# Gated short-convolution branch of the conv mixer: where the three-tap sum ends up before it is multiplied by its gate

A Trainium2 kernel in Tile, reviewed for correctness before it was run.

## The reference

~~~python
import jax, jax.numpy as jnp
from jax import lax
import numpy as np
D_MODEL = 1024
BATCH = 1
SEQ = 256
DEPTH = 2
D_CONV_A = 512
CONV_A_WIDTH = 3
D_CONV_B = 512
CONV_B_WIDTH = 31
N_HEADS = 16
HEAD_DIM = 64
D_ATTN = N_HEADS * HEAD_DIM
BLOCK_Q = 128
N_GROUPS = 4
EXPERTS_PER_GROUP = 8
N_EXPERTS = N_GROUPS * EXPERTS_PER_GROUP
TOP_K = 2
D_EXPERT = 512
ROW_CHUNK = 256
LN_EPS = 1e-5
DEEPNORM_ALPHA = (2 * DEPTH) ** 0.25
DEEPNORM_BETA = (8 * DEPTH) ** -0.25
N_EVEN = (DEPTH + 1) // 2
N_ODD = DEPTH // 2
D_IN_EVEN = 3 * D_CONV_A + 2 * D_CONV_B
D_MIX_EVEN = D_CONV_A + D_CONV_B
kernel_name = "hybrid_conv_stickbreak_hmoe_deepnorm"
def layer_norm(x, g, b):
    xf = x.astype(jnp.float32)
    mu = jnp.mean(xf, axis=-1, keepdims=True)
    var = jnp.mean(jnp.square(xf - mu), axis=-1, keepdims=True)
    y = (xf - mu) * lax.rsqrt(var + LN_EPS)
    return (y * g + b).astype(x.dtype)
def causal_depthwise_conv(x, w):
    k = w.shape[0]
    return lax.conv_general_dilated(
        x, w[:, None, :].astype(x.dtype), window_strides=(1,), padding=[(k - 1, 0)],
        dimension_numbers=("NWC", "WIO", "NWC"), feature_group_count=x.shape[-1])
def conv_mixers(x, w_in, conv_a, conv_b_w, conv_b_bias, norm_b_g, norm_b_b, w_out):
    u = jnp.einsum("bsd,de->bse", x, w_in)
    a_b, a_c, a_v, b_val, b_gate = jnp.split(
        u, [D_CONV_A, 2 * D_CONV_A, 3 * D_CONV_A, 3 * D_CONV_A + D_CONV_B], axis=-1)
    y_a = a_b * causal_depthwise_conv(a_c * a_v, conv_a)
    g = b_val * jax.nn.sigmoid(b_gate)
    g = causal_depthwise_conv(g, conv_b_w) + conv_b_bias
    y_b = jax.nn.silu(layer_norm(g, norm_b_g, norm_b_b))
    return jnp.einsum("bse,ed->bsd", jnp.concatenate([y_a, y_b], axis=-1), w_out)
def stick_breaking_attention(x, w_qkv, w_o):
    b, s, _ = x.shape
    qkv = jnp.einsum("bsd,de->bse", x, w_qkv).reshape(b, s, 3, N_HEADS, HEAD_DIM)
    q = qkv[:, :, 0].transpose(0, 2, 1, 3)
    k = qkv[:, :, 1].transpose(0, 2, 1, 3)
    v = qkv[:, :, 2].transpose(0, 2, 1, 3)
    scale = HEAD_DIM ** -0.5
    outs = []
    for blk in range(s // BLOCK_Q):
        q0 = blk * BLOCK_Q
        kv_len = q0 + BLOCK_Q
        qb = q[:, :, q0:kv_len]
        kb = k[:, :, :kv_len]
        vb = v[:, :, :kv_len]
        z = jnp.einsum("bhqd,bhkd->bhqk", qb, kb,
                       preferred_element_type=jnp.float32) * scale
        t_idx = q0 + jnp.arange(BLOCK_Q)[:, None]
        s_idx = jnp.arange(kv_len)[None, :]
        causal = s_idx < t_idx
        log_keep = jnp.where(causal, jax.nn.log_sigmoid(-z), 0.0)
        later = lax.cumsum(log_keep, axis=3, reverse=True) - log_keep
        a = jnp.where(causal, jnp.exp(jax.nn.log_sigmoid(z) + later), 0.0)
        outs.append(jnp.einsum("bhqk,bhkd->bhqd", a.astype(vb.dtype), vb))
    o = jnp.concatenate(outs, axis=2).transpose(0, 2, 1, 3).reshape(b, s, D_ATTN)
    return jnp.einsum("bse,ed->bsd", o, w_o)
def hierarchical_moe(x, rg_w, rg_b, re_w, re_b, w_up, w_down):
    b, s, d = x.shape
    h = x.reshape(-1, d)
    t = h.shape[0]
    g_logits = jnp.matmul(h, rg_w).astype(jnp.float32) + rg_b
    grp = jnp.argmax(g_logits, axis=-1)
    g_gate = jnp.take_along_axis(jax.nn.softmax(g_logits, axis=-1), grp[:, None], axis=-1)
    e_logits = (jnp.matmul(h, re_w).astype(jnp.float32) + re_b).reshape(t, N_GROUPS, EXPERTS_PER_GROUP)
    e_logits = jnp.take_along_axis(e_logits, grp[:, None, None], axis=1)[:, 0]
    top_val, top_idx = lax.top_k(e_logits, TOP_K)
    weights = (g_gate * jax.nn.softmax(top_val, axis=-1)).reshape(-1)
    ids = (grp[:, None] * EXPERTS_PER_GROUP + top_idx).reshape(-1).astype(jnp.int32)
    n_assign = t * TOP_K
    order = jnp.argsort(ids)
    sorted_ids = ids[order]
    tok = order // TOP_K
    sizes = jnp.bincount(ids, length=N_EXPERTS)
    padded = (sizes + ROW_CHUNK - 1) // ROW_CHUNK * ROW_CHUNK
    pad_end = jnp.cumsum(padded)
    pad_start = pad_end - padded
    start = jnp.cumsum(sizes) - sizes
    dest = pad_start[sorted_ids] + jnp.arange(n_assign) - start[sorted_ids]
    n_chunks = -(-n_assign // ROW_CHUNK) + N_EXPERTS
    rows = jnp.zeros((n_chunks * ROW_CHUNK, d), h.dtype).at[dest].set(h[tok])
    chunk_expert = jnp.minimum(
        jnp.searchsorted(pad_end, jnp.arange(n_chunks) * ROW_CHUNK, side="right"), N_EXPERTS - 1)
    def expert_chunk(args):
        xc, e = args
        gate, up = jnp.split(jnp.matmul(xc, w_up[e]), 2, axis=-1)
        return jnp.matmul(jax.nn.silu(gate) * up, w_down[e])
    y_rows = lax.map(expert_chunk, (rows.reshape(n_chunks, ROW_CHUNK, d), chunk_expert))
    y = y_rows.reshape(-1, d)[dest] * weights[order][:, None].astype(h.dtype)
    out = jnp.zeros((t, d), h.dtype).at[tok].add(y)
    return out.reshape(b, s, d)
def setup_inputs(seed: int = 0) -> dict:
    key = jax.random.key(seed)
    ks = jax.random.split(key, 24)
    nrm = jax.random.normal
    f32 = jnp.float32
    x = nrm(ks[0], (BATCH, SEQ, D_MODEL), f32)
    even_w_in = nrm(ks[1], (N_EVEN, D_MODEL, D_IN_EVEN), f32) * D_MODEL ** -0.5
    even_conv_a = nrm(ks[2], (N_EVEN, CONV_A_WIDTH, D_CONV_A), f32) * CONV_A_WIDTH ** -0.5
    even_conv_b_w = nrm(ks[3], (N_EVEN, CONV_B_WIDTH, D_CONV_B), f32) * CONV_B_WIDTH ** -0.5
    even_conv_b_bias = nrm(ks[4], (N_EVEN, D_CONV_B), f32) * 0.02
    even_norm_b_g = 1.0 + 0.1 * nrm(ks[5], (N_EVEN, D_CONV_B), f32)
    even_norm_b_b = 0.02 * nrm(ks[6], (N_EVEN, D_CONV_B), f32)
    even_w_out = nrm(ks[7], (N_EVEN, D_MIX_EVEN, D_MODEL), f32) * (D_MIX_EVEN ** -0.5 * DEEPNORM_BETA)
    v_scale = jnp.concatenate([jnp.ones((2 * D_ATTN,), f32), jnp.full((D_ATTN,), DEEPNORM_BETA, f32)])
    odd_w_qkv = nrm(ks[8], (N_ODD, D_MODEL, 3 * D_ATTN), f32) * D_MODEL ** -0.5 * v_scale
    odd_w_o = nrm(ks[9], (N_ODD, D_ATTN, D_MODEL), f32) * (D_ATTN ** -0.5 * DEEPNORM_BETA)
    ln_mix_g = 1.0 + 0.1 * nrm(ks[10], (DEPTH, D_MODEL), f32)
    ln_mix_b = 0.02 * nrm(ks[11], (DEPTH, D_MODEL), f32)
    ln_ffn_g = 1.0 + 0.1 * nrm(ks[12], (DEPTH, D_MODEL), f32)
    ln_ffn_b = 0.02 * nrm(ks[13], (DEPTH, D_MODEL), f32)
    router_group_w = nrm(ks[14], (DEPTH, D_MODEL, N_GROUPS), f32) * D_MODEL ** -0.5
    router_group_b = 0.01 * nrm(ks[15], (DEPTH, N_GROUPS), f32)
    router_expert_w = nrm(ks[16], (DEPTH, D_MODEL, N_EXPERTS), f32) * D_MODEL ** -0.5
    router_expert_b = 0.01 * nrm(ks[17], (DEPTH, N_EXPERTS), f32)
    expert_w_up = nrm(ks[18], (DEPTH, N_EXPERTS, D_MODEL, 2 * D_EXPERT), f32) * D_MODEL ** -0.5
    expert_w_down = nrm(ks[19], (DEPTH, N_EXPERTS, D_EXPERT, D_MODEL), f32) * (D_EXPERT ** -0.5 * DEEPNORM_BETA)
    return {"x": x, "even_w_in": even_w_in, "even_conv_a": even_conv_a,
            "even_conv_b_w": even_conv_b_w, "even_conv_b_bias": even_conv_b_bias,
            "even_norm_b_g": even_norm_b_g, "even_norm_b_b": even_norm_b_b,
            "even_w_out": even_w_out, "odd_w_qkv": odd_w_qkv, "odd_w_o": odd_w_o,
            "ln_mix_g": ln_mix_g, "ln_mix_b": ln_mix_b, "ln_ffn_g": ln_ffn_g, "ln_ffn_b": ln_ffn_b,
            "router_group_w": router_group_w, "router_group_b": router_group_b,
            "router_expert_w": router_expert_w, "router_expert_b": router_expert_b,
            "expert_w_up": expert_w_up, "expert_w_down": expert_w_down}
def reference(x, even_w_in, even_conv_a, even_conv_b_w, even_conv_b_bias, even_norm_b_g,
              even_norm_b_b, even_w_out, odd_w_qkv, odd_w_o, ln_mix_g, ln_mix_b, ln_ffn_g,
              ln_ffn_b, router_group_w, router_group_b, router_expert_w, router_expert_b,
              expert_w_up, expert_w_down):
    for layer in range(DEPTH):
        i = layer // 2
        if layer % 2 == 0:
            mix = conv_mixers(x, even_w_in[i], even_conv_a[i], even_conv_b_w[i],
                              even_conv_b_bias[i], even_norm_b_g[i], even_norm_b_b[i],
                              even_w_out[i])
        else:
            mix = stick_breaking_attention(x, odd_w_qkv[i], odd_w_o[i])
        x = layer_norm(DEEPNORM_ALPHA * x + mix, ln_mix_g[layer], ln_mix_b[layer])
        ffn = hierarchical_moe(x, router_group_w[layer], router_group_b[layer],
                               router_expert_w[layer], router_expert_b[layer],
                               expert_w_up[layer], expert_w_down[layer])
        x = layer_norm(DEEPNORM_ALPHA * x + ffn, ln_ffn_g[layer], ln_ffn_b[layer])
    return x
_drawn_inputs = setup_inputs
def setup_inputs(seed=0):
    import zlib
    import numpy as np
    out = dict(_drawn_inputs(seed))
    spreads = {}
    factors = {'even_conv_b_bias': 5.441,
     'even_norm_b_b': 8.0,
     'router_group_b': 34.405,
     'router_expert_b': 8.0}
    for name, (base, spread) in spreads.items():
        noise = np.random.default_rng([zlib.crc32(name.encode()), seed]).standard_normal(out[name].shape)
        drawn = base * np.exp(spread * noise) if base else spread * noise
        out[name] = __import__('jax').numpy.asarray(drawn.astype(out[name].dtype))
    for name, factor in factors.items():
        out[name] = (out[name] * factor).astype(out[name].dtype)
    return out
~~~

## The kernel before

This version passed the check below.

Parts that the change does not touch are left out, as marked.

~~~python
import math
from collections import deque
from contextlib import ExitStack
import concourse.bass as bass
import concourse.tile as tile
from concourse import mybir
from concourse._compat import with_exitstack
F32 = mybir.dt.float32
BF = mybir.dt.bfloat16
I32 = mybir.dt.int32
U32 = mybir.dt.uint32
F32R = mybir.dt.float32r
AF = mybir.ActivationFunctionType
OP = mybir.AluOpType
AX = mybir.AxisListType
SLOTS = 64
RING = 25
NEG = -1.0e30
class Ring:
    def __init__(self, nc, pool, n):
        self.nc, self.pool = nc, pool
        self.idle, self.reserved = n, 0
        self.plan, self.held, self.floor = deque(), {}, 0
    def tile(self, name, dt=F32):
        assert self.idle > 0, name
        self.idle -= 1
        return self.pool.tile([128, 2048], dt, tag="slot", name=name)
# ... lines 28 to 32 left out
    def pump(self):
        while self.plan:
# ... lines 35 to 38 left out
            for key, src in zip(keys, srcs):
                self.held[key] = self.tile("w_" + "_".join(map(str, key))).rearrange("p (k c) -> p k c", k=src.shape[1])
# ... lines 41 to 46 left out
    def take(self, name, dt=F32):
        assert self.reserved > 0, name
        self.reserved -= 1
        return self.tile(name, dt)
# ... lines 51 to 64 left out
def tile_trunk(ctx: ExitStack, tc: tile.TileContext, x_in, xT_in, w_in, w_out, w_qkv, w_o, prm_in, par_in, w_up, w_dn,
               out):
    nc = tc.nc
    T, V, S, G = nc.tensor, nc.vector, nc.scalar, nc.gpsimd
    D, SEQ = 1024, 256
    E, FE, NG = 32, 512, 4
    KD = D // 128
    ALPHA = 4.0 ** 0.25
    EPS = 1e-5
    cst = ctx.enter_context(tc.tile_pool(name="cst", bufs=1))
    psp = ctx.enter_context(tc.tile_pool(name="psp", bufs=1, space=bass.MemoryType.PSUM))
    ctx.enter_context(tc.manual_schedule())
    bank = [psp.tile([128, 512], F32, name=f"bank{i}") for i in range(8)]
    ring = Ring(nc, ctx.enter_context(tc.tile_pool(name="ring", bufs=RING)), RING)
    xs = cst.tile([128, 2, D], F32, name="xs")
# ... lines 80 to 83 left out
    jp, prm = t3[:, 1672:1800].bitcast(I32), t3[:, 1032:1308]
    pT, nrow = prm[:, 0:148].rearrange("p (t c) -> p t c", t=4), prm[:, 148:276]
    par = cst.tile([128, 744], F32, name="par")
    rw = par[:, 0:576].rearrange("p (l k c) -> p l k c", l=2, k=KD)
# ... lines 88 to 110 left out
    CONV = [(nm, i) for g in (("bg", "bv"), ("ac", "av", "ab")) for i in range(2) for nm in g]
# ... lines 112 to 118 left out
    QKV = [(x[0], int(x[1])) for x in ("v0", "v1", "q0", "k0", "q1", "k1", "v2", "v3", "q2", "k2", "q3", "k3")]
# ... lines 120 to 126 left out
    zero = cst.tile([128, 1], BF, name="zero")
    V.memset(zero, 0.0)
    zeros = [zero.to_broadcast([128, n]) for n in (128, 512)]
    ident = cst.tile([128, 128], F32, name="ident")
    V.tensor_scalar(ident, jp, 0.0, None, op0=OP.is_equal)
    identb = cst.tile([128, 128], BF, name="identb")
    V.tensor_scalar(identb, jp, 0.0, None, op0=OP.is_equal)
    trib = cst.tile([128, 128], BF, name="trib")
    V.tensor_scalar(trib, jp, 0.0, None, op0=OP.is_gt)
    ones = cst.tile([128, 1], BF, name="ones")
    V.memset(ones, 1.0)
    onesb = ones.to_broadcast([128, 128])
    maskb = cst.tile([128, 128], BF, name="maskb")
    V.tensor_scalar(maskb, jp, 0.0, NEG, op0=OP.is_le, op1=OP.mult)
    ntri = cst.tile([128, 128], F32R, name="ntri")
    V.tensor_scalar(ntri, jp, 0.0, -1.0, op0=OP.is_le, op1=OP.mult)
    none = cst.tile([128, 1], F32R, name="none")
    V.tensor_scalar(none, jp[:, 0:1], 0.0, -1.0, op0=OP.mult, op1=OP.add)
    nones = none.to_broadcast([128, 128])
    cm = cst.tile([128, 4], F32, name="cm")
# ... lines 147 to 149 left out
    gbr = cst.tile([128, 128], F32R, name="gbr")
    pick = cst.tile([128, 64], F32R, name="pick")
# ... lines 152 to 155 left out
    num = cst.tile([128, SLOTS + 1], F32, name="num")
    G.iota(num, pattern=[[1, SLOTS + 1]], base=0, channel_multiplier=0, allow_small_or_imprecise_dtypes=True)
    eid, slotid = num[:, 0:32], num[:, 1:SLOTS + 1]
    prio = cst.tile([128, 4], F32, name="prio")
    G.iota(prio, pattern=[[-1, 4]], base=4, channel_multiplier=0, allow_small_or_imprecise_dtypes=True)
    def evac(i, dst, src):
        if i % 2:
            S.activation(dst, src, AF.Copy)
        else:
            V.tensor_copy(dst, src)
# ... lines 166 to 168 left out
    def split(src, h, l, lo=None):
        S.activation(h, src, AF.Copy)
        (lo or V).tensor_tensor(l, src, h.bitcast(F32), op=OP.subtract)
    def turn_rows(n, b, col, xx, xv):
# ... lines 173 to 187 left out
        def high(q):
# ... lines 189 to 191 left out
            else:
                S.activation(h, v, AF.Copy)
        def low(q):
            v, h, l = parts[q]
            V.tensor_tensor(l, v, h.bitcast(F32), op=OP.subtract)
        return turn, gain, high, low
    class Split:
        def __init__(self, keys, lo=None, depth=2):
            self.todo, self.parts, self.lo, self.depth = deque(keys), {}, lo or {}, depth
        def halves(self):
            key = self.todo.popleft()
            w, n = ring[key], ring[key].shape[1] // 2
            self.parts[key] = hl = [ring.take(f"w{i}", F32R).rearrange("p (k c) -> p k c", k=2 * n) for i in range(2)]
            def half(i):
                c = slice(i * n, i * n + n)
                lo = self.lo.get(key, self.lo.get(key[0]))
                split(w[:, c], hl[0][:, c], hl[1][:, c], lo[i] if isinstance(lo, tuple) else lo)
                if i:
                    ring.free(key)
            return [lambda i=i: half(i) for i in range(2)]
        def ahead(self):
            while self.todo and len(self.parts) < self.depth:
                for half in self.halves():
                    half()
        def __getitem__(self, key):
            self.ahead()
            return self.parts[key]
        def drop(self, key):
            del self.parts[key]
            (ring.give if self.todo else ring.release)(2)
    def mm3(o, a, b, first, last):
        T.matmul(o, a[0], b[0], start=first, stop=False, skip_group_check=True)
        T.matmul(o, a[0], b[1], start=False, stop=False, skip_group_check=True)
        T.matmul(o, a[1], b[0], start=False, stop=last, skip_group_check=True)
    def mm3_sum(o, w, x, ks, first, last, swap=False):
        for i, (p, q) in enumerate(((0, 0), (0, 1), (1, 0))):
            for k in ks:
                a, b = w(p, k), x(q, k)
                if swap:
                    a, b = b, a
                T.matmul(o, a, b, start=first and i == 0 and k == ks[0],
                         stop=last and i == 2 and k == ks[-1], skip_group_check=True)
    def table(name):
        S.preload_act_table_set(name)
    st = cst.tile([128, 2, 2, 6], F32, name="st")
    mv = cst.tile([128, 2, 2], F32, name="mv")
    lt = cst.tile([128, 2, 4], F32, name="lt")
    def norm_rows():
        S.activation(gbr, nrow, AF.Copy)
        G.tensor_tensor(gbr[64:128], nrow[64:128], gbr[64:128].bitcast(F32), op=OP.subtract)
    def router_weights_by_gain():
        for l in range(2):
            bk = bank[2 + l][0:1, 256:292]
            for k in range(KD):
                T.matmul(bk, rowP[:, k, 2 + l:3 + l], rw[:, l, k, :], start=(k == 0), stop=False)
            T.matmul(bk, cm[0:1, 1:2], rb[:, l, :], start=False, stop=True)
            S.activation(rb[:, l, :], bk, AF.Copy)
            G.tensor_tensor(rw[:, l], rw[:, l], rowP[:, :, l:l + 1].to_broadcast([128, KD, 36]), op=OP.mult)
    def row_bcast(banks, i, kinds=(0, 1), between=lambda j: None):
        for j, (kind, h) in enumerate((kind, h) for kind in kinds for h in range(2)):
            between(j)
            for q in range(4):
                r = 16 * (2 * (i // 2) + kind) + 8 * (i % 2) + 4 * h + q
                T.matmul(bank[banks[j]][:, q * 128:(q + 1) * 128], pick[:, r:r + 1].to_broadcast([128, 128]), gbr,
                         start=(q == 0), stop=(q == 3), skip_group_check=True)
    def add_residual(acc):
        for b in range(2):
            for h in range(2):
                T.matmul(bank[acc[b][h]], aident, xs[:, b, h * 512:(h + 1) * 512], start=True, stop=False,
                         skip_group_check=True)
    def seed_residual(bk, b, h, pairs=False):
        T.matmul(bank[bk], *zeros, start=True, stop=False, skip_group_check=True)
        o, x = bank[bk], xs[:, b, h * 512:(h + 1) * 512]
        V.tensor_scalar(by2(o) if pairs else o, as2(x) if pairs else x, ALPHA, None, op0=OP.mult)
    def norm_steps(acc, nt, b, pairs=False):
        v, t, r, m = (lt[:, b, i:i + 1] for i in range(4))
        def var():
            V.bn_aggr(mv[:, b, :], st[:, b])
            S.activation(t, mv[:, b, 1:2], AF.Ln, bias=cm[:, 2:3])
            S.activation(r, t, AF.Exp, scale=-0.5, bias=cm[:, 3:4])
            V.tensor_scalar(v, mv[:, b, 1:2], -1.0, -EPS, op0=OP.mult, op1=OP.add)
        def root():
            V.scalar_tensor_tensor(t, r, v, r, op0=OP.mult, op1=OP.mult)
            V.scalar_tensor_tensor(r, t, 3.0 * 0.5 ** (2.0 / 3.0), r, op0=OP.add, op1=OP.mult)
            V.tensor_scalar(m, mv[:, b, 0:1], r, -1.0, op0=OP.mult, op1=OP.mult)
        def res():
            o, x = zip(*((as2(nt[:, b, h * 512:h * 512 + 512]), by2(bank[acc[b][h]])) if pairs else
                         (nt[:, b, h * 512:h * 512 + 512], bank[acc[b][h]]) for h in range(2)))
            V.tensor_scalar(o[0], x[0], mv[:, b, 0:1], r, op0=OP.subtract, op1=OP.mult)
            S.activation(o[1], x[1], AF.Identity, scale=r, bias=m)
        return [lambda h=h: V.bn_stats(st[:, b, h, :], bank[acc[b][h]]) for h in range(2)] + [var, root, res]
    def scale_shift(gb, pairs=False):
        for i, op in enumerate((OP.mult, OP.add)):
            for b in range(2):
                for h in range(2):
                    x = xs[:, b, h * 512:(h + 1) * 512]
                    g = bank[gb[2 * i + h]]
                    x, g = (as2(x), by2(g)) if pairs else (x, g)
                    V.tensor_tensor(x, x, g, op=op)
    def mixer_conv():
        t1, t2 = (ring.take(f"t{i}") for i in range(2))
        gpad = t1[:, 0:1144].rearrange("p (t c) -> p t c", t=4)
        rs, nt, tm = (t1[:, 1144 + i * 256:1400 + i * 256] for i in range(3))
        cv = t2[:, 0:1024].rearrange("p (t c) -> p t c", t=4)
        sg = t2[:, 1024:2048].rearrange("p (t c) -> p t c", t=4)
        apad = t3[:, 0:1032].rearrange("p (t c) -> p t c", t=4)
        sga = [bank[6 + t // 2][:, t % 2 * 256:t % 2 * 256 + 256] for t in range(4)]
        sq = t1[:, 0:1024].rearrange("p (t c) -> p t c", t=4)
        tms = [tm, nt, cv[:, 3]]
        acc = [bank[t % 2][:, t // 2 * 256:t // 2 * 256 + 256] for t in range(4)]
        V.memset(gpad[:, :, 0:30], 0.0)
        V.memset(apad[:, :, 0:2], 0.0)
        xh, xl = (ring.take(n, F32R).rearrange("p (k c) -> p k c", k=KD) for n in ("xh", "xl"))
        xx = (xh, xl)
        order = deque([2, 3, 4, 5] * 5)
        def ubank():
            return bank[order.popleft()][:, 0:256]
        def u_sum(bk, w, t, ks):
            mm3_sum(bk, lambda p, k: w[p][:, k, (t % 2) * 128:(t % 2) * 128 + 128], lambda p, k: xx[p][:, k], ks,
                    ks[0] == 0, ks[-1] == KD - 1)
        def u_tile(nm, t):
            w = ws[nm, t // 2]
            bk = ubank()
            for h in range(2):
                u_sum(bk, w, t, range(4 * h, 4 * h + 4))
            if t % 2:
                ws.drop((nm, t // 2))
            return bk
        conv, pool, POOL = deque(), deque(), range(16, 31)
        def taps(n):
            for _ in range(min(n, len(conv))):
                t, j, last = conv.popleft()
                g, p, o = gpad[:, t], pT[:, t], cv[:, t] if last else acc[t]
                if j == 31:
                    V.tensor_tensor(o, acc[t], rs, op=OP.add)
                else:
                    V.scalar_tensor_tensor(o, g[:, j:j + 256], p[:, j:j + 1], acc[t], op0=OP.mult, op1=OP.add)
        def pool_taps(n):
            for _ in range(min(n, len(pool))):
                t, j = pool.popleft()
                g, p = gpad[:, t], pT[:, t]
                if j == POOL[0]:
                    S.activation(rs, g[:, j:j + 256], AF.Copy, scale=p[:, j:j + 1])
                else:
                    m = tms[j % 3]
                    S.activation(m, g[:, j:j + 256], AF.Copy, scale=p[:, j:j + 1])
                    G.tensor_tensor(rs, rs, m, op=OP.add)
        first = ("bg", 0)
        w = ring[first]
        hl = [ring.take(f"w{i}", F32R).rearrange("p (k c) -> p k c", k=KD) for i in range(2)]
        bks = [ubank(), ubank()]
        warm(16, 0)
        for h in range(2):
            for j in (2 * h, 2 * h + 1):
                c = slice(2 * j, 2 * j + 2)
                split(xT[:, c], xh[:, c], xl[:, c])
            c = slice(4 * h, 4 * h + 4)
            split(w[:, c], hl[0][:, c], hl[1][:, c])
            for t in range(2):
                u_sum(bks[t], hl, t, range(4 * h, 4 * h + 4))
        ring.free(first)
        ring.release(1)
        ws = Split(CONV[1:] + [("wout", 2), ("wout", 3)],
                   {("bv", 1): G, "ac": G, "av": G, "ab": G, "wout": G}, 3)
        ws.parts[first] = hl
        ws.ahead()
        ws.drop(first)
        for i in range(2):
            ts = (2 * i, 2 * i + 1)
            for t in ts:
                S.activation(sg[:, t], bks[t % 2] if i == 0 else u_tile("bg", t), AF.Sigmoid)
                taps(9)
            for t in ts:
                V.tensor_tensor(gpad[:, t, 30:286], u_tile("bv", t), sg[:, t], op=OP.mult)
                S.activation(acc[t], gpad[:, t, 0:256], AF.Identity, scale=pT[:, t, 0:1], bias=pT[:, t, 34:35])
                taps(6)
            if i == 0:
                conv.extend((t, j, j == 30) for j in range(1, 31) for t in (0, 1))
            else:
                conv.extend((t, j, j == 30) for j in range(1, 31) for t in (2, 3) if t == 2 or j < POOL[0])
                pool.extend((3, j) for j in POOL)
        table("natural_log_exp_and_others")
        y = ring.take("y", F32R).rearrange("p (h k c) -> p h k c", h=2, k=4)
        yh, yl = y[:, 0], y[:, 1]
        for i in range(2):
            ts = (2 * i, 2 * i + 1)
            if i == 0:
                norm_rows()
            for t in ts:
                S.activation(apad[:, t, 2:258], u_tile("ac", t), AF.Copy)
                taps(6)
                pool_taps(2 * i)
            for t in ts:
                a = apad[:, t, 2:258]
                V.tensor_tensor(a, u_tile("av", t), a, op=OP.mult)
                taps(6)
                pool_taps(2)
            if i == 1:
                router_weights_by_gain()
            for t in ts:
                S.activation(sga[t], apad[:, t, 0:256], AF.Copy, scale=pT[:, t, 31:32])
            for j in (1, 2):
                for t in ts:
                    V.scalar_tensor_tensor(sga[t], apad[:, t, j:j + 256], pT[:, t, 31 + j:32 + j], sga[t],
                                           op0=OP.mult, op1=OP.add)
            for t in ts:
                S.activation(sg[:, t], sga[t], AF.Copy)
                V.tensor_tensor(sg[:, t], u_tile("ab", t), sg[:, t], op=OP.mult)
                taps(6)
                pool_taps(2)
        pool_taps(100)
        ring.release(3)
        conv.append((3, 31, True))
        taps(1000)
        for j in range(4):
            T.matmul(bank[4 + j], *zeros, start=True, stop=False, skip_group_check=True)
            S.activation(bank[4 + j], xs[:, j // 2, j % 2 * 512:j % 2 * 512 + 512], AF.Copy, scale=ALPHA)
        def mix_a(k, blks=(0, 1), halves=(0, 1)):
            w = ring["wout", k // 2]
            for b in blks:
                for h in halves:
                    T.matmul(bank[4 + 2 * b + h], sg[:, k, b * 128:(b + 1) * 128], w[:, k % 2, h * 512:(h + 1) * 512],
                             start=False, stop=False, skip_group_check=True)
        def mix_b(k, b):
            w = ws["wout", 2 + k // 2]
            for h in range(2):
                mm3(bank[4 + 2 * b + h], [p[:, k, b * 128:(b + 1) * 128] for p in (yh, yl)],
                    [p[:, k % 2, h * 512:(h + 1) * 512] for p in w], False, k == 3)
        mu, var = bank[2][:, 0:256], bank[3][:, 0:256]
        def mean(t):
            T.matmul(mu, cmean, cv[:, t], start=(t == 0), stop=(t == 3))
        mix_a(0)
        mix_a(1)
        ring.free(("wout", 0))
        mean(0)
        mean(1)
        mix_a(2, (0,))
        mean(2)
        mean(3)
        for t in range(4):
            V.tensor_tensor(cv[:, t], cv[:, t], mu, op=OP.subtract)
            S.activation(sq[:, t], cv[:, t], AF.Square)
        mix_a(2, (1,))
        for t in range(4):
            T.matmul(var, cmean, sq[:, t], start=(t == 0), stop=(t == 3))
        V.tensor_scalar(tm, var, EPS, None, op0=OP.add)
        S.activation(rs, tm, AF.Ln)
        S.activation(rs, rs, AF.Exp, scale=-0.5)
        table("silu_and_others")
        V.scalar_tensor_tensor(nt, rs, -0.5, tm, op0=OP.mult, op1=OP.mult)
        V.tensor_tensor(nt, nt, rs, op=OP.mult)
        V.scalar_tensor_tensor(rs, nt, 1.5, rs, op0=OP.add, op1=OP.mult)
        for t in range(4):
            V.tensor_tensor(cv[:, t], cv[:, t], rs, op=OP.mult)
            S.activation(cv[:, t], cv[:, t], AF.Silu, scale=pT[:, t, 35:36], bias=pT[:, t, 36:37])
        for t in range(4):
            V.tensor_copy(yh[:, t], cv[:, t])
            V.tensor_tensor(yl[:, t], cv[:, t], yh[:, t].bitcast(F32), op=OP.subtract)
        table("natural_log_exp_and_others")
        row_bcast([0, 1, 2, 3], 0, (0, 1), lambda i: mix_a(3, (i // 2,), (i % 2,)))
        ring.free(("wout", 1))
        ws["wout", 3]
        for b in range(2):
            for k in range(4):
                mix_b(k, b)
        ws.drop(("wout", 2))
        ws.drop(("wout", 3))
        ring.give(3)
    def mixer_attn(acc, ws):
        n = xs
        xx = [ring.take(c, F32R).rearrange("p (k c) -> p k c", k=KD) for c in ("xh", "xl")]
        xv = ring.take("xv").rearrange("p (k c) -> p k c", k=KD)
        vv = ring.take("v").rearrange("p (b c) -> p b c", b=2)
        order = deque([0, 1, 2, 3, 2, 3] + [4, 5, 6, 7] * 8)
        def pbank():
            return bank[order.popleft()][:, 0:256]
        def v_tile(i, b):
            w = ws.parts["v", i]
            bk = pbank()
            for h in range(2):
                mm3_sum(bk, lambda p, k: w[p][:, k], lambda p, k: xx[p][:, k, b * 128:(b + 1) * 128],
                        range(4 * h, 4 * h + 4), h == 0, h == 1, True)
            if b:
                ws.drop(("v", i))
            evac(b, vv[:, b, i * 256:(i + 1) * 256], bk)
        n0, n1 = (norm_steps(acc, n, b) for b in range(2))
        turn0, gain0, high0, low0 = turn_rows(n, 0, 4, xx, xv)
        turn1, gain1, high1, low1 = turn_rows(n, 1, 4, xx, xv)
        v0, v1 = ws.halves(), ws.halves()
        for f in n0[:3] + n1[:1] + v0[:1] + n0[3:] + v0[1:] + n1[1:2] + [turn0]:
            f()
        warm(9, 4, True)
        gain0(0)
        gain0(1)
        high0(0)
        n1[2]()
        high0(1)
        low0(0)
        low0(1)
        v1[0]()
        n1[3]()
        n1[4]()
        v1[1]()
        v_tile(0, 0)
        turn1()
        gain1(0)
        gain1(1)
        high1(0)
        low1(0)
        high1(1)
        low1(1)
        ws.depth = 3
        ws.ahead()
        ring.give(1)
        ws.depth = 4
        ws.ahead()
        v_tile(1, 0)
        v_tile(0, 1)
        v_tile(1, 1)
        ws.depth = 2
        scale_shift([4, 5, 6, 7])
        qs, kk = (ring.take(n, F32R).rearrange("p (t h c) -> p t h c", t=4, h=2) for n in ("q", "k"))
        spa, hl = ring.take("spa"), ring.take("sphl", F32R)
        sp, aT = (spa[:, i * 768:(i + 1) * 768].rearrange("p (h c) -> p h c", h=2) for i in range(2))
        sph, spl = (hl[:, i * 768:(i + 1) * 768].rearrange("p (h c) -> p h c", h=2) for i in range(2))
        kl = hl[:, 1536:2048].rearrange("p (t c) -> p t c", t=2)
        rows = [slice(hh * 64, hh * 64 + 64) for hh in range(2)]
        o_hl = []
        def qk_tile(nm, t):
            key = (nm, t // 2)
            w = ws.parts[key]
            bk = pbank()
            for k in range(KD):
                mm3(bk, [p[:, k, (t % 2) * 128:(t % 2) * 128 + 128] for p in w], [p[:, k] for p in xx],
                    k == 0, k == KD - 1)
            if t % 2:
                ws.drop(key)
            x = (qs if nm == "q" else kk)[:, t % 4]
            for hh, r in enumerate(rows):
                S.activation(x[r, hh], bk[r], AF.Copy, scale=0.125 if nm == "q" else 1.0)
            for hh, r in enumerate(rows):
                o, h = x[rows[1 - hh], hh], x[r, hh]
                if nm == "q":
                    V.scalar_tensor_tensor(o, bk[r], 0.125, h.bitcast(F32), op0=OP.mult, op1=OP.subtract)
                else:
                    V.tensor_tensor(kl[r, t % 2], bk[r], h.bitcast(F32), op=OP.subtract)
                    V.tensor_copy(o, h)
        def s1(t):
            zz = [bank[2 * (t % 2) + hh] for hh in range(2)]
            for c0, c1, k0 in ((0, 256, 0), (256, 384, 128)):
                for hh in range(2):
                    r, q = rows[hh], qs[:, t % 4, hh, k0:256]
                    T.matmul(zz[hh][:, c0:c1], kk[:, t % 4, hh, k0:k0 + 128], q, start=(c0 == 0), stop=False,
                             skip_group_check=True)
                    T.matmul(zz[hh][:, c0:c1], kl[r, t % 2, k0:k0 + 128], q[r], start=False, stop=False,
                             skip_group_check=True)
            for hh in range(2):
                for c in (0, 256):
                    T.matmul(zz[hh][:, c:c + 128], identb, maskb, start=False, stop=False, skip_group_check=True)
            for hh in range(2):
                S.activation(sp[:, hh], zz[hh][:, 0:384], AF.Abs)
            S.activation(sp, sp, AF.Exp, scale=-1.0)
            S.activation(sp, sp, AF.Ln, bias=1.0)
            for hh in range(2):
                V.scalar_tensor_tensor(sp[:, hh], zz[hh][:, 0:384], 0.0, sp[:, hh], op0=OP.max, op1=OP.add)
            V.tensor_copy(sph, sp)
            V.tensor_tensor(spl, sp, sph.bitcast(F32), op=OP.subtract)
            if t != 5:
                ws.ahead()
        def s2(t):
            zz = [bank[2 * (t % 2) + hh] for hh in range(2)]
            for hh in range(2):
                for p in (sph, spl):
                    T.matmul(zz[hh][:, 0:384], ntri, p[:, hh], start=False, stop=False, skip_group_check=True)
                    T.matmul(zz[hh][:, 128:256], nones, p[:, hh, 256:384], start=False, stop=(p is spl),
                             skip_group_check=True)
                S.activation(aT[:, hh], zz[hh][:, 0:384], AF.Exp)
        def s3(t):
            o = pbank() if t < 5 else bank[2 * (t % 2)][:, 0:256]
            for c0, c1, b in ((0, 256, 0), (128, 256, 1)):
                for hh in range(2):
                    c = (2 * t + hh) * 64
                    T.matmul(o[hh * 64:hh * 64 + 64, c0:c1], vv[:, b, c:c + 64],
                             aT[:, hh, 256 * b:256 * b + c1 - c0], start=(b == 0), stop=(b == 1),
                             skip_group_check=True)
            if not o_hl:
                o_hl.extend(ring.take(c, F32R).rearrange("p (k c) -> p k c", k=KD) for c in ("oh", "ol"))
            split(o, o_hl[0][:, t], o_hl[1][:, t])
        def wo(t, blks=(0, 1)):
            w = ws.parts["wo", t // 2]
            for b in blks:
                for h in range(2):
                    mm3(bank[4 + 2 * b + h], [p[:, t, b * 128:(b + 1) * 128] for p in o_hl],
                        [p[:, t % 2, h * 512:(h + 1) * 512] for p in w], False, t == KD - 1)
        q, k = (lambda t: qk_tile("q", t)), (lambda t: qk_tile("k", t))
        v = lambda i: (v_tile(i // 2, i % 2))
        a = lambda _: ws.ahead()
        for step in ((q, 0), (q, 1), (a, 0), (k, 0), (k, 1), (s1, 0), (q, 2), (q, 3), (s2, 0),
                     (s1, 1), (k, 2), (s3, 0), (k, 3), (s2, 1), (s1, 2), (v, 4), (s3, 1), (v, 5), (s2, 2), (s1, 3),
                     (v, 6), (s3, 2), (v, 7), (s2, 3), (a, 0), (q, 4), (s3, 3), (q, 5), (a, 0), (k, 4), (k, 5), (s1, 4),
                     (q, 6), (q, 7), (s2, 4), (s1, 5), (k, 6), (a, 0), (s3, 4), (k, 7), (s2, 5)):
            step[0](step[1])
        for j in range(4):
            seed_residual(4 + j, j // 2, j % 2)
        s1(6)
        ring.release(2)
        s3(5)
# ... lines 599 to 620 left out
    lm = cst.tile([128, 2, 32], F32, name="lm")
    sm = cst.tile([128, 6, 2], F32, name="sm")
    g4 = cst.tile([128, 2, 2, 4], F32, name="g4")
    t8 = cst.tile([128, 2, 8], F32, name="t8")
    i8 = cst.tile([128, 2, 8], U32, name="i8")
    A12 = cst.tile([128, 2, 2, 32], BF, name="A12")
    Ab = cst.tile([128, 2, 32], BF, name="Ab")
    W = cst.tile([128, 2, 32], F32, name="W")
    posm = cst.tile([128, 2, 32], F32, name="posm")
    cnt = cst.tile([128, 32], F32, name="cnt")
    ext = cst.tile([128, 32], F32, name="ext")
    exs = cst.tile([128, 1], F32, name="exs")
    exi = cst.tile([128, 1], I32, name="exi")
    P = cst.tile([128, 2, 2, 2 * SLOTS], BF, name="P")
    x3 = cst.tile([128, 2, D], BF, name="x3")
    W3 = cst.tile([128, 3, 2, 32], BF, name="W3")
    CT = [cst.tile([128, 256], F32R, name=f"CT{i}") for i in range(2)]
    ws_slot = cst.tile([128, 2], F32, name="ws_slot")
# ... lines 639 to 756 left out
    def split_rows(c, i):
# ... lines 758 to 760 left out
        if i == 0:
            S.activation(x1[:, b, c], x, AF.Copy)
        elif i == 1:
            G.tensor_tensor(x, x, x1[:, b, c], op=OP.subtract)
            S.activation(x2[:, b, c], x, AF.Copy)
        else:
            V.tensor_tensor(x3[:, b, c], x, x2[:, b, c], op=OP.subtract)
# ... lines 768 to 818 left out
    def h_out(first=False):
        hs = [m["hs"][first][:, 4 * h:4 * h + 4].rearrange("p (i k) c -> p i k c", k=2) for h in range(2)]
        evac(int(first), hs[0], by2(bank[4]))
        S.activation(hs[1], by2(bank[5]), AF.Copy)
    def swiglu(first=False):
        hs = m["hs"][first]
# ... lines 825 to 834 left out
    def y_out(i):
        w, (yh, yl) = ws_slot[:, i:i + 1], m["y"]
        for h in range(2):
            c = slice(h * 512, h * 512 + 512)
            S.activation(yh[:, c], bank[6 + h], AF.Copy, scale=w)
            V.scalar_tensor_tensor(yl[:, c], bank[6 + h], w, yh[:, c].bitcast(F32), op0=OP.mult, op1=OP.subtract)
    def combine(i, hs=range(2), last=False, l=0):
# ... lines 842 to 845 left out
    oc = cst.tile([128, 1], F32, name="oc")
# ... lines 847 to 849 left out
    ef = cst.tile([128, 2], F32, name="ef")
    ei = cst.tile([128, 1], I32, name="ei")
    pc = cst.tile([128, 2], F32, name="pc")
    wc = cst.tile([128, 2], F32, name="wc")
    wc3 = cst.tile([128, 3, 2], BF, name="wc3")
# ... lines 855 to 904 left out
    def experts(l, early, tail):
        NP = E // 2
        OVF = 13
# ... lines 908 to 979 left out
    FFN = [[0, 1], [2, 3]]
# ... lines 981 to 1007 left out
    def finish(b, h):
# ... lines 1009 to 1011 left out
        else:
            S.activation(x, x, AF.Copy, scale=r)
            G.tensor_tensor(x, x, s, op=OP.add)
        nc.sync.dma_start(ov[:, b, halves[h]], xs[:, b, halves[h]])
# ... lines 1016 to 1029 left out
_INS = ['x', 'xT', 'w_in', 'w_out', 'w_qkv', 'w_o', 'prm', 'par', 'expert_w_up', 'expert_w_down']
_OUTS = [((1, 256, 1024), 'float32')]
def _lay_out(_np, x, even_w_in, even_conv_a, even_conv_b_w, even_conv_b_bias, even_norm_b_g, even_norm_b_b, even_w_out,
# ... lines 1033 to 1044 left out
    prm = _np.concatenate([taps.reshape(37, 4, 128).transpose(2, 1, 0).reshape(128, 148),
                           _np.tile(norms.reshape(64, 128), (2, 1))], 1)
    router = _np.concatenate([router_group_w, router_expert_w], 2).reshape(2, 4, 128, 2, 36).transpose(2, 0, 1, 3, 4)
    par = _np.concatenate([router.reshape(128, 576), norms.reshape(8, 8, 128).transpose(2, 1, 0).reshape(128, 64),
                           norms[0:4].reshape(4, 4, 128, 2).transpose(2, 1, 3, 0).reshape(128, 32),
                           _np.tile(_np.concatenate([router_group_b, router_expert_b], 1).reshape(1, 72), (128, 1))], 1)
# ... lines 1051 to 1053 left out
def kernel(**inputs):
# ... lines 1055 to 1060 left out
    for name in _INS:
        a = _np.ascontiguousarray(inputs[name])
        arrays[f"in_{name}_dram"] = a
        args.append(nc.dram_tensor(f"in_{name}_dram", a.shape, mybir.dt.from_np(a.dtype), kind="ExternalInput").ap())
    for i, (shape, dtype) in enumerate(_OUTS):
        dt = mybir.dt.from_np(_np.dtype(dtype))
        args.append(nc.dram_tensor(f"out_{i}_dram", shape, dt, kind="ExternalOutput").ap())
# ... lines 1068 to 1072 left out
~~~

## The change

The width-3 causal convolution of branch A is summed in PSUM in `sga[t]`: ScalarE writes the first tap and VectorE adds the other two. The change has the last VectorE tap write its sum straight into the SBUF tile `sg[:, t]`, where the gate multiply expects it. That makes the ScalarE copy from `sga[t]` to `sg[:, t]` unnecessary. It takes four ScalarE instructions and a V-to-S-to-V round trip out of the mixer without changing the arithmetic.

~~~diff
--- before.py
+++ after.py
@@ -391,12 +391,11 @@
             for t in ts:
                 S.activation(sga[t], apad[:, t, 0:256], AF.Copy, scale=pT[:, t, 31:32])
             for j in (1, 2):
                 for t in ts:
-                    V.scalar_tensor_tensor(sga[t], apad[:, t, j:j + 256], pT[:, t, 31 + j:32 + j], sga[t],
-                                           op0=OP.mult, op1=OP.add)
+                    V.scalar_tensor_tensor(sga[t] if j == 1 else sg[:, t], apad[:, t, j:j + 256],
+                                           pT[:, t, 31 + j:32 + j], sga[t], op0=OP.mult, op1=OP.add)
             for t in ts:
-                S.activation(sg[:, t], sga[t], AF.Copy)
                 V.tensor_tensor(sg[:, t], u_tile("ab", t), sg[:, t], op=OP.mult)
                 taps(6)
                 pool_taps(2)
         pool_taps(100)
~~~

## The check

The check is the build for the chip, then a run in the instruction-level simulator with its race detector on. The run must end, and the outputs must be finite and agree with the reference within bounds. The ways it can end:

A. it passes
B. a data race: two accesses to the same memory (SBUF, PSUM or DRAM) that nothing orders, a PSUM bank conflict among them
C. a semaphore race: a wait that different increments can meet, or an increment or clear that is not ordered with a wait and can change what the wait sees
D. deadlock or hang: instructions wait on each other for ever, whether the build finds the cycle, the simulator stops, or the run times out
E. NaN or inf turns up in an output or on the way
F. wrong values: finite, but they differ from the reference by more than the check allows
G. a read of memory that was never written or still holds another tile's data, or an access out of bounds
H. the build refuses the kernel: no space, an operand or instruction that the hardware rules do not allow, or a check of the builder such as low-precision accumulation
I. the chip stops the program with an error

## The review, before the run

**Values, trip by trip.** For `i` = 0 the tiles are t = 0, 1, and for `i` = 1 they are t = 2, 3. ScalarE writes `sga[t] = tap0 * apad[t, 0:256]`. At j = 1 the output is `sga[t]`, in place as before. At j = 2 the output is `sg[:, t]`, with `in1 = sga[t]` holding taps 0 and 1.

The j loop is outside and the t loop inside, so both partial sums exist before either j = 2 instruction reads them. The removed `S.activation(sg[:, t], sga[t], AF.Copy)` copied fp32 to fp32. `t2` is taken with the default dtype F32, so the new write stores the same fp32 result. No rounding is lost or added.

**Life of `sg`.** Its earlier content is the sigmoid of `bg`, written by ScalarE. It is last read in `V.tensor_tensor(gpad[:, t, 30:286], u_tile("bv", t), sg[:, t], ...)`. Both trips of that first loop are emitted before the second loop begins. The new write is on VectorE, the engine of that last read, and follows it in program order; the tile framework tracks this overwrite and orders it after the read.

The multiply `V.tensor_tensor(sg[:, t], u_tile("ab", t), sg[:, t], ...)` follows both j = 2 writes. That is a same-engine read after write, which DVE's pipeline drain alone does not make safe. The tile framework tracks it like every other VectorE chain here, for example the taps on `acc[t]`. `mix_a` reads `sg` on TensorE only after the multiply.

**PSUM banks 6 and 7.** `sga` for t = 0, 1 lies in bank 6 and for t = 2, 3 in bank 7. The accesses are now an S write, a V read and write at j = 1, and a V read at j = 2. The S read at the end is gone.

The next user is `T.matmul(bank[4 + j], *zeros, start=True, ...)`. It must now wait for VectorE's j = 2 read instead of ScalarE's copy. `bank` tiles are ordinary tracked tiles, so that dependency comes from the recorded access. `u_tile` rotates only through banks 2 to 5 (`deque([2, 3, 4, 5] * 5)`), so the `ab` matmuls do not touch banks 6 or 7. The written-bits of those banks are still set by the `zeros` matmul before anything accumulates.

**Operand rules.** The new form takes SBUF in0, an SBUF `[P,1]` scalar, PSUM in1 and SBUF out. This is the pattern of the last B tap: `V.scalar_tensor_tensor(o, g[:, j:j + 256], p[:, j:j + 1], acc[t], ...)` with `o = cv[:, t]`. VectorE takes only one tensor from PSUM, which satisfies the rule on the Trainium skill's "PSUM — Partial Sum Buffer" page. All operands start at partition 0, so the quadrant hazard does not arise. Shapes are [128, 256] on in0, in1 and out.

**Indices.** `apad[:, t, j:j + 256]` with j = 2 ends at 258, the padded width. `pT[:, t, 31 + j:32 + j]` reaches column 33. Columns 34 to 36 hold the bias and norm terms. None of these changed.

**Deadlock.** One instruction is removed per t and one output is redirected. Ring takes, frees and gives, the `order` deque and `ws.drop` calls stay in the same order. Every new dependency points backward in emitted order, so no cycle can form. No hand-written semaphore exists in the changed area.

**Slot reuse.** `t2` is still held until after `mix_a`. VectorE's last tap takes the place of ScalarE's copy as a writer of the same region and no lifetime moves. `tms` borrows `cv[:, 3]`, which does not overlap `sg` (columns 1024 to 2047).

**Least trust.** The first matmul into banks 6 and 7 after the branch deserves the least. Its ordering used to come through ScalarE and now rests on the VectorE read at j = 2. That read is a plain operand of a tracked PSUM tile, so the dependency is recorded and the order is kept.

Chances: A 96%, B 1%, C 0.5%, D 0.5%, E 0.3%, F 0.7%, G 0.4%, H 0.5%, I 0.1%.

Forecast: A.

## The result

The version passed the check. It also gave the right result on a Trainium2 chip.

## An earlier try

An earlier version of this change was refused by the build:

~~~text
AssertionError: tensor_tensor: in0 and in1 cannot both be in PSUM; an instruction reads at most one non-scalar input from PSUM (copy one to SBUF first)
  line 1068, in kernel: tile_trunk(tc, *args)
  line 980, in tile_trunk: mixer_conv()
  line 398, in mixer_conv: V.tensor_tensor(sg[:, t], u_tile("ab", t), sga[t], op=OP.mult)
~~~

From that version to this one:

~~~diff
--- before.py
+++ after.py
@@ -386,22 +386,22 @@
                 V.tensor_tensor(a, u_tile("av", t), a, op=OP.mult)
                 taps(6)
                 pool_taps(2)
             if i == 1:
                 router_weights_by_gain()
             for t in ts:
                 S.activation(sga[t], apad[:, t, 0:256], AF.Copy, scale=pT[:, t, 31:32])
             for j in (1, 2):
                 for t in ts:
-                    V.scalar_tensor_tensor(sga[t], apad[:, t, j:j + 256], pT[:, t, 31 + j:32 + j], sga[t],
-                                           op0=OP.mult, op1=OP.add)
+                    V.scalar_tensor_tensor(sga[t] if j == 1 else sg[:, t], apad[:, t, j:j + 256],
+                                           pT[:, t, 31 + j:32 + j], sga[t], op0=OP.mult, op1=OP.add)
             for t in ts:
-                V.tensor_tensor(sg[:, t], u_tile("ab", t), sga[t], op=OP.mult)
+                V.tensor_tensor(sg[:, t], u_tile("ab", t), sg[:, t], op=OP.mult)
                 taps(6)
                 pool_taps(2)
         pool_taps(100)
         ring.release(3)
         conv.append((3, 31, True))
         taps(1000)
         for j in range(4):
             T.matmul(bank[4 + j], *zeros, start=True, stop=False, skip_group_check=True)
             S.activation(bank[4 + j], xs[:, j // 2, j % 2 * 512:j % 2 * 512 + 512], AF.Copy, scale=ALPHA)
~~~

## Why

The sum has to leave PSUM before the gate multiply, and the change still does that. `u_tile("ab", t)` returns `bk`, which `ubank()` takes from `bank[order.popleft()][:, 0:256]`, so the first input of the multiply is in PSUM. The second input must therefore be in SBUF. `sg[:, t]` is a slice of `t2`, a ring tile, so it qualifies.

The earlier try decides this point. It dropped the ScalarE copy, left both taps writing `sga[t]`, and gave `sga[t]` to the multiply. The build refused it with "in0 and in1 cannot both be in PSUM". In the version before, the copy was what moved the sum to SBUF. The passing version gives that job to the last tap, `sga[t] if j == 1 else sg[:, t]`. That tap reads one tensor from PSUM, `sga[t]`. Its other tensor, `apad`, and its scalar, `pT`, are in SBUF. The last tap of branch B already has this form for tiles 0 to 2: `acc[t]` in PSUM and `cv[:, t]` as output.

The numbers hold because the accumulator is still read from the right place. At j = 1 the instruction reads and writes `sga[t]`. At j = 2 it reads `sga[t]`, now holding taps 0 and 1, and writes the full sum to `sg[:, t]`. The tile is fp32, so the old copy did no conversion that could be missed. Two slips would give wrong values, neither of them run. If j = 1 also wrote `sg`, the j = 2 read of `sga[t]` would lose tap 1. If j = 2 took `sg[:, t]` as its last input, it would add the old sigmoid in place of taps 0 and 1.

The VectorE order in one trip of `i`, with the pair of tiles called first and second, is: j = 1 first, j = 1 second, j = 2 first, j = 2 second, multiply first, then the `taps(6)` work, then multiply second. In this chain each read of a `sga` or `sg` value that VectorE has just written has at least one VectorE instruction between it and the write. The `taps(6)` work is not spaced that way: in the second trip its taps on `acc[2]` follow one another directly. The Trainium skill's "VectorE: DVE Perf Modes" page says a same-engine read right after a write can be stale on silicon, and that a semaphore or one intervening instruction removed it. Here the tile framework also tracks the dependency, so correctness does not rest on that spacing alone.

`sg` is not overwritten early. The sigmoid in it is last read by VectorE in the `bv` multiply of the first loop, which ends before the second loop starts. The new writer is later in code order, and the tile framework tracks the dependency on that read.

Banks 6 and 7 hold `sga`. Their next writer is the `zeros` matmul with `start=True` into `bank[4 + j]`. Its last predecessor there is now the VectorE tap at j = 2, an ordinary read of a tracked tile. The race detector found nothing.

The evidence does not settle whether the change saves time, since no timing is shown. It does not show the waits that were generated. The earlier try stopped in the build, so its ordering and its values were not run.

## On a chip

The check counts a PSUM bank conflict among the data races it looks for, and the version passed it; the Trainium skill's "PSUM — Partial Sum Buffer" page says that on the chip a collision lets the run finish with an error status and mostly wrong data in the colliding reads. Here the version was also reported right on a Trainium2 chip, which covers what was run there. Nothing shown says how many chip runs were made.

## The review in hindsight

The forecast was right. Two steps decided it. The first was "At j = 2 the output is `sg[:, t]`, with `in1 = sga[t]` holding taps 0 and 1." The second was the operand check that found one PSUM tensor in the redirected tap.

There is one real gap. The limit of one PSUM tensor was applied to the redirected tap only. It was not applied to the multiply that consumes the result, although the deleted copy was what kept that multiply legal. `ubank()` returns a slice of `bank`, so `u_tile("ab", t)` is in PSUM and the second input has to be in SBUF. The earlier try failed on that line.

The review instead put its least trust in the first matmul into banks 6 and 7. That ordering is an ordinary tracked dependency, and no trouble with it was reported from the simulator or the chip. The gap did not change the answer, because the multiply does read `sg[:, t]`.

## What to carry to other kernels

When a copy out of PSUM is removed, check every later reader of that value as well as the instruction that takes over the write. A VectorE instruction may take one tensor from PSUM, and here the build refuses two. If the other input of a consumer is a matmul result still in its bank, the sum has to reach SBUF first. Where a VectorE instruction does the last accumulation, it can write to SBUF while it reads the partial sum as its one PSUM tensor; check that the old content of that SBUF tile has no reader left. A matmul cannot do this, since TensorE writes to PSUM only.
